# A change to a kernel

A Trainium2 kernel in raw Bass. Each change is traced through the code before it is run; then its result is given, and at the end why.

## The inputs

From the reference program:

~~~python
D_MODEL = 1024
BATCH = 1
SEQ = 1024
DEPTH = 1
DEC_BATCH = 1
DEC_SEQ = 1024
PAST_LEN = 128
N_RET_HEADS = 8
RET_QK_DIM = D_MODEL // 16
RET_V_DIM = D_MODEL // N_RET_HEADS
RET_QK = N_RET_HEADS * RET_QK_DIM
RET_V = N_RET_HEADS * RET_V_DIM
CHUNK = 128
ROPE_BASE = 10000.0
POOL_WINDOWS = (2, 4, 8, 16)
N_POOL_GROUPS = 4
POOL_WIDTH = D_MODEL // 2
POOL_GROUP_IN = POOL_WIDTH // N_POOL_GROUPS
POOL_GROUP_OUT = D_MODEL // N_POOL_GROUPS
D_FF = 128 * ((8 * D_MODEL // 3 + 127) // 128)
CONV_WIDTH = 3
N_MOD = 6
EPS = 1e-6
IN_WIDTH = 2 * RET_QK + 2 * RET_V + POOL_WIDTH + 2 * D_MODEL
IN_SPLITS = (RET_QK, 2 * RET_QK, 2 * RET_QK + RET_V, 2 * RET_QK + 2 * RET_V,
             2 * RET_QK + 2 * RET_V + POOL_WIDTH, 2 * RET_QK + 2 * RET_V + POOL_WIDTH + D_MODEL)
kernel_name = "gated_retention_pool_encoder"
_drawn_inputs = setup_inputs
def setup_inputs(seed: int = 0) -> dict:
    key = jax.random.key(seed)
    ks = jax.random.split(key, 24)
    f32 = jnp.float32
    nrm = lambda k, shape, scale: jax.random.normal(k, shape, f32) * scale
    base_logit = jnp.log(2.0 ** (5.0 + jnp.arange(N_RET_HEADS, dtype=f32)) - 1.0)
    return {
        "x_prompt": nrm(ks[0], (BATCH, SEQ, D_MODEL), 1.0),
        "x_sample": nrm(ks[1], (DEC_BATCH, DEC_SEQ, D_MODEL), 1.0),
        "c_prompt": nrm(ks[2], (BATCH, D_MODEL), 1.0),
        "c_sample": nrm(ks[3], (DEC_BATCH, D_MODEL), 1.0),
        "w_ada": nrm(ks[4], (DEPTH, D_MODEL, N_MOD * D_MODEL), D_MODEL ** -0.5),
        "b_ada": nrm(ks[5], (DEPTH, N_MOD * D_MODEL), 0.02),
        "g_mix": 1.0 + nrm(ks[6], (DEPTH, D_MODEL), 0.05),
        "w_in": nrm(ks[7], (DEPTH, D_MODEL, IN_WIDTH), D_MODEL ** -0.5),
        "ret_decay_f": base_logit[None, :] + nrm(ks[8], (DEPTH, N_RET_HEADS), 0.1),
        "ret_decay_b": base_logit[None, :] + nrm(ks[9], (DEPTH, N_RET_HEADS), 0.1),
        "ret_gn_gain": 1.0 + nrm(ks[10], (DEPTH, RET_V), 0.05),
        "w_pool_grp": nrm(ks[11], (DEPTH, N_POOL_GROUPS, POOL_GROUP_IN, POOL_GROUP_OUT), POOL_GROUP_IN ** -0.5),
        "pool_scale": 1.0 + nrm(ks[12], (DEPTH, D_MODEL), 0.1),
        "w_out": nrm(ks[13], (DEPTH, D_MODEL, D_MODEL), D_MODEL ** -0.5),
        "g_ffn": 1.0 + nrm(ks[14], (DEPTH, D_MODEL), 0.05),
        "w_up": nrm(ks[15], (DEPTH, D_MODEL, 2 * D_FF), D_MODEL ** -0.5),
        "conv_w": nrm(ks[16], (DEPTH, CONV_WIDTH, 2 * D_FF), CONV_WIDTH ** -0.5),
        "conv_b": nrm(ks[17], (DEPTH, 2 * D_FF), 0.02),
        "w_down": nrm(ks[18], (DEPTH, D_FF, D_MODEL), D_FF ** -0.5),
        "g_final": 1.0 + nrm(ks[19], (D_MODEL,), 0.05),
    }
def setup_inputs(seed=0):
    import zlib
    import numpy as np
    out = dict(_drawn_inputs(seed))
    spreads = {}
    factors = {'ret_gn_gain': 4.165, 'conv_b': 4.596}
    for name, (base, spread) in spreads.items():
        noise = np.random.default_rng([zlib.crc32(name.encode()), seed]).standard_normal(out[name].shape)
        drawn = base * np.exp(spread * noise) if base else spread * noise
        out[name] = __import__('jax').numpy.asarray(drawn.astype(out[name].dtype))
    for name, factor in factors.items():
        out[name] = (out[name] * factor).astype(out[name].dtype)
    return out
~~~

## The kernel

This version passes the check below. Parts that the changes do not touch are left out, as marked.

~~~python
import functools
import itertools
from contextlib import ExitStack
import numpy as np
import concourse.bass as bass
import concourse.mybir as mybir
F32 = mybir.dt.float32
F32R = mybir.dt.float32r
ACT = mybir.ActivationFunctionType
ALU = mybir.AluOpType
P = 128
D = 1024
S = 1024
KC = D // P
TT = S // P
HALF = 512
N_SEQ = 2
# ... lines 18 to 21 left out
FC = D_FF // P
CHUNK_PAIRS = FC // 2
POOL_W = 512
EPS = 1e-6
# ... lines 26 to 34 left out
C_ID = C_DIFN + P
# ... lines 36 to 40 left out
T_DK, T_DC, T_GAIN, T_PS, T_LGF, T_LGB, T_LGQ, T_POOL = 0, 4, 6, 8, 10, 12, 14, 16
T_BUILT = 16
T_ALL = T_BUILT + POOL_COLS
R_BADA, R_GMIX, R_GAIN, R_PS, R_GFFN, R_C, R_GFIN, R_ALL = 0, 48, 56, 64, 72, 80, 96, 104
ADA_RING = KC
ADA_COLS = 2 * D
# ... lines 47 to 51 left out
LATE_RING = 2
LATE_AT = ((0, 0, 0, 0, 2, 2), (2, 2, 2, 2, 2, 2), (2, 2, 2, 2, 2, 2), (2, 2, 0, 0, 0, 0))
OUT_UNIT_AT = (2, 4, 5)
KQ = KC // 2
SETS = FC
PRODUCTS = 7
# ... lines 58 to 62 left out
BANK_A, BANK_C = 2, 1
DOWN_BANK = (0, 2, 1, 3)
STEPS_DOWN = PRODUCTS * CHUNK_PAIRS
# ... lines 66 to 72 left out
RING = 8
OPEN_IN = (32, 32, 0, 0, 0, 0, 0, 0)
UP_LOADS = 4 * (SETS - 2)
LOADS = UP_LOADS + 2 * STEPS_DOWN
# ... lines 77 to 83 left out
NORM_AT = [m for m in range(3 * CHUNK_PAIRS + 7, STEPS_DOWN) if m % CHUNK_PAIRS not in (3, 4, 5, 6)][:20]
STAT_BANK, RSTD_BANK = (5, 1), (7, 3)
OUT_BANK = (2, 3, 0, 1)
OUT_STORED = PAIRS - 1
OUT_STEPS = PRODUCTS * PAIRS
OUT_LOADS = OUT_STEPS + PRODUCTS * OUT_STORED
# ... lines 90 to 95 stand in the diff
    TIMES = {"first": 1, "mix": PAIRS, "out": 1, "mid": 1, "ffn": 1, "swap": 1, "last": 1}
    def __init__(self, sem, setup=0, **per):
        self.sem, self.setup, self.per = sem, setup, per
    def at(self, where, n):
        region, seq, it = where
        base = self.setup + n
        for r, _ in self.ORDER[:self.ORDER.index((region, seq))]:
            base += sum(self.counts(r))
        return self.sem, base + sum(self.counts(region)[:it])
# ... lines 105 to 107 left out
STEPS = {
# ... lines 109 to 122 left out
SET_BANK = (0, 3, 0)
# ... lines 124 to 133 left out
def mix_slots():
    slots, before, held = {}, {}, {}
# ... lines 136 to 171 left out
    half = DK // 2
    inv = np.float32(10000.0) ** (-np.arange(half, dtype=np.float32) / np.float32(half))
    ang = np.arange(S, dtype=np.float32)[:, None] * inv[None, :].astype(np.float32)
    for col, f in ((C_COS, np.cos), (C_SIN, np.sin)):
# ... lines 176 to 193 left out
def encoder_program(nc, x, xt, vec, conv, w_ada, w_late, c_row, w_in, decay_f, decay_b, w_pool, w_out, w_up, w_down, consts, y):
    ctx = ExitStack()
    with ctx:
        def sb(name, shape, dt=F32, stack=ctx):
            return stack.enter_context(nc.sbuf_tensor(name, shape, dt))
        def sem(name):
            return ctx.enter_context(nc.semaphore(name))
        ps = ctx.enter_context(nc.psum_tensor("ps", [P, 4, 2 * HALF], F32))
        ps_row = ps[:, :, :].rearrange("p a b -> p (a b)")
        def at(name, kib, shape, dt=F32):
            return nc.alloc_sbuf_tensor_at(name, shape, dt, offset=FIXED + int(kib * 1024))
        cst = sb("cst", [P, C_ALL])
        ones = sb("ones", [P, P])
        vecT = sb("vecT", [P, R_ALL])
        convT = sb("convT", [P, 2 * FC, 4])
        modT = sb("modT", [P, N_SEQ, 48])
# ... lines 210 to 215 left out
        y_ms = sb("y_ms", [P, TT])
        y_rstd = sb("y_rstd", [P, TT])
# ... lines 218 to 223 left out
        ident = cst[:, C_ID:C_ID + P]
        xT = [at(f"xT{s}", (0, 112)[s], [P, KC, S]) for s in range(N_SEQ)]
# ... lines 226 to 281 left out
        y_sq = [[at(f"y_sq{s}_{half}", kib, [P, KC, HALF]) for half, kib in enumerate((180, (96, 0)[s]))]
                for s in range(N_SEQ)]
        y_diag = at("y_diag", 184, [P, S])
        y_row = at("y_row", 180, [P, S])
# ... lines 286 to 289 left out
        def tally(name, setup=0, **per):
            return Tally(sem(name), setup, **per)
# ... lines 292 to 344 left out
        t_hi = tally("t_hi_done", 0, mid=4)
        t_lo = tally("t_lo_done", 0, mid=4)
# ... lines 347 to 365 stand in the diff
        dec_done = tally("dec_done", 0, mix=2)
        wpool_in = tally("wpool_in", 0, mix=16)
# ... lines 368 to 395 left out
        ring_in = [tally(f"ring_in{r}", 0, mix=16 * sum((j + 6) % RING == r for j in range(MIX_LOADS)), out=16 * sum((j + 4) % RING == r for j in range(OUT_LOADS)),
                         ffn=OPEN_IN[r] + 16 * sum((j + 4) % RING == r for j in range(LOADS)))
# ... lines 398 to 416 left out
        a_lo = tally("a_lo_done", 0, out=OUT_STEPS, ffn=STEPS_DOWN)
        down_done = tally("down_done", 0, **{r: PRODUCTS * (n + 3) for r, n in STEPS_OF.items()})
        x_updated = tally("x_updated", 0, out=4 * PRODUCTS, ffn=4 * PRODUCTS)
# ... lines 420 to 524 left out
        def act_of(seq, m):
            return [act_ring[seq][:, m % ACT_RING, n, :] for n in range(2)]
        def bank_of_set(s):
# ... lines 528 to 537 stand in the diff
            return slice(n * HALF, (n + 1) * HALF)
        def slot_of(where, step):
            return place(where[0], step)[0]
        def filled(where, step):
            slot, turn = place(where[0], step)
            return full[slot].at(where, turn)
# ... lines 544 to 548 left out
        def sq_view(ap, n):
            return ap.rearrange("p (a b) -> p a b", a=n)
# ... lines 551 to 558 left out
        def _(sp):
            sp.dma_start(cst[:, C_ID:C_ID + P], consts[:, C_ID:C_ID + P]).then_inc(const_in, 16)
            sp.dma_start(vecT[:, :], vec).then_inc(vec_in, 16)
# ... lines 562 to 564 left out
            def early_tile(half, k):
                if half:
                    sp.wait_ge(ada_used, k + 1)
                cols = w_ada_v[:, k, 0:ADA_COLS].rearrange("p (a b) -> p a b", a=2)[:, :, half * HALF:(half + 1) * HALF]
# ... lines 569 to 716 left out
            def store_y(where, places, ready):
                seq = where[1]
                for half, d in places:
                    sp.wait_ge(*ready(half, d))
                    sp.dma_start(y[seq * D + d * P:seq * D + (d + 1) * P, half_of(half)],
                                 xT[seq][:, d, half_of(half)]).then_inc(y_out.sem, 16)
# ... lines 723 to 725 left out
            for seq in range(N_SEQ):
# ... lines 727 to 831 left out
                for j in range(LOADS):
# ... lines 833 to 836 left out
                    if seq == 0 and j == UP_LOADS + 40:
                        unit_store(CHUNK_PAIRS - 1)
                    if j % 8 == 4 and 12 <= j <= UP_LOADS + 4:
                        store_gated(where, (j - 12) // 8)
                    if j == UP_LOADS + 28:
# ... lines 842 to 853 stand in the diff
                pe.wait_ge(*mix_hi.at(where, q + 1))
                pe.wait_ge(*mix_lo.at(where, q + 1))
                return [mix_out(where[2], q)[:, n, :] for n in range(2)]
            def weight_piece(where, piece):
                q = PIECE_NO[piece]
                pe.wait_ge(*piece_hi.at(where, q + 1))
                pe.wait_ge(*piece_lo.at(where, q + 1))
                return [piece_slot(q)[:, n, :] for n in range(2)]
            def product(where, s, o):
                seq, w, i = where[1], weight_piece(where, ("set", s, o)), ORDER_UP[o]
                piece = PRODUCT_PIECE[i]
                bank = {0: bank_of_set(s), 1: BANK_A, 2: BANK_C, 3: BANK_C}.get(i, bank_of_set(s))
                for k in range(KQ):
                    high, low = hc_hi[seq][:, piece, k, :], hc_lo[seq][:, piece, k, :]
                    cols = slice(k * P, (k + 1) * P)
                    for n, (a, b) in enumerate(((w[0], high), (w[1], high), (w[0], low))):
                        ins = pe.matmul(ps_row[:, half_of(bank)], a[:, cols], b, start=i in (0, 1, 3) and k == 0 and n == 0,
                                        stop=k == KQ - 1 and n == 2, skip_group_check=True)
                ins.then_inc(product_done.sem, 1)
# ... lines 873 to 948 left out
            def opening_sets(where, mid):
                seq = where[1]
                def row(s, l, half, w, piece, piece_lo, k, passes, start, stop):
                    high, low = hc_hi[seq][:, piece, k, :], piece_lo[:, k, :]
                    cols = slice(k * P, (k + 1) * P)
# ... lines 954 to 976 left out
                def second_half(s, l, part, w, k):
                    piece, low = ((6, hc_hi[seq][:, 5, :, :]), (2, hc_lo[seq][:, 2, :, :]))[part]
# ... lines 979 to 992 left out
            def bank_free(where, n, j):
# ... lines 994 to 999 left out
                else:
                    pe.wait_ge(*x_updated.at(where, 4 * (n - 2) + j + 1))
# ... lines 1002 to 1008 stand in the diff
                    high, low = act_of(seq, m)
                    for j in range(4):
# ... lines 1011 to 1014 left out
                        bank = 4 * (n % 2) + DOWN_BANK[j]
                        for p, (a, b) in enumerate(((w[0], high), (w[1], high), (w[0], low))):
                            ins = pe.matmul(ps_row[:, half_of(bank)], a[:, j * P:(j + 1) * P], b,
                                            start=i in (0, 1, 3) and c == 0 and p == 0,
                                            stop=c == CHUNK_PAIRS - 1 and p == 2, skip_group_check=True)
                        if c == CHUNK_PAIRS - 1:
                            ins.then_inc(down_done.sem, 1)
                    if c < CHUNK_PAIRS - 1:
# ... lines 1023 to 1050 stand in the diff
                if half:
                    pe.wait_ge(*y_row_done.at(where, 1))
                pe.matmul(ps_row[:, half_of(Y_RSTD_BANK[where[0]])], ones[:, :], y_diag[:, half_of(half)],
                          start=True, stop=True).then_inc(y_spread.sem, 1)
            def turn(where, step, source):
                slot = slot_of(where, step)
                for t in range(TT):
                    ins = pe.transpose(ps[:, slot, t * P:(t + 1) * P], source(t), ident)
                ins.then_inc(full[slot].sem, 1)
            def spread_rstd(where, halves=(0, 1)):
                slot = slot_of(where, "R0")
                for b in halves:
                    pe.wait_ge(*diag_done.at(where, b + 1))
                    of_half = diag[1 if where[0] == "swap" else 0][:, b * HALF:(b + 1) * HALF]
                    pe.matmul(ps[:, slot, b * HALF:(b + 1) * HALF], ones[:, :], of_half,
                              start=True, stop=True).then_inc(full[slot].sem, 1)
# ... lines 1067 to 1093 left out
            def first_qkv(where, pre):
                count, seq = [0], where[1]
                def qkv_step(w, k, t):
                    slot = (1, 2, 3, 0)[t // 2]
# ... lines 1098 to 1245 left out
            for seq in range(N_SEQ):
                kT, tokb, kdp, merged, qT, qdT = mix_buffers[seq][:6]
                pre = ("swap", 0, 0) if seq else first
                for pr in range(PAIRS):
# ... lines 1250 to 1282 left out
                    def branch_b(h):
                        slot = slot_of(where, f"BB{h}")
# ... lines 1285 to 1324 left out
                for n in range(PRODUCTS):
                    out_product(("out", seq, 0), n)
                mid = ("mid", seq, 0)
                where = ("ffn", seq, 0)
                opening_sets(where, mid)
                for s in range(2, SETS):
                    ordinary_set(where, s)
# ... lines 1332 to 1339 stand in the diff
                _, seq, pr = where
                kind, n, o = mix_kind(pr, q)
# ... lines 1342 to 1347 left out
                act.activation(mix_out(pr, q)[:, 0, :], mix_raw(mix_load(pr, q)), ACT.Copy).then_inc(mix_hi.sem, 1)
# ... lines 1349 to 1352 left out
            def copy_qkv(where, o):
# ... lines 1354 to 1360 left out
                act.activation(dst, sq_view(ps[:, Q_SLOT[ORDER_UP[o]], :], 4), ACT.Copy).then_inc(q_copied.sem, 1)
            def copy_unit(where, s, o):
# ... lines 1363 to 1376 left out
                bank = BANK_C if o == 1 else SET_BANK[s]
# ... lines 1378 to 1452 left out
            def t_piece_high(where, n):
# ... lines 1454 to 1457 left out
                if seq and n == 0:
                    act.wait_ge(*y_stat.at(("swap", 0, 0), 2))
                elif seq and n == 1:
                    act.wait_ge(*y_out.at(("swap", 0, 0), 16 * 2 * KC))
                piece, source = t_source(seq, n)
                act.activation(piece[0], source, ACT.Copy).then_inc(h_hi.sem, 1)
            def square_x(where, t):
# ... lines 1465 to 1468 left out
                act.activation(x_spare[:, t % 2, :] if seq else x_tile(seq, t), x_tile(seq, t), ACT.Square,
                               scale=D ** -0.5, accum_out=x_ms[:, t:t + 1]).then_inc(x_squared.sem, 1)
            def load_x(seq, t):
                act.dma_start(x_tile(seq, t), x[seq * S + t * P:seq * S + (t + 1) * P, :]).then_inc(x_in[t].sem, 16)
            def load_turned(k):
                act.dma_start(xT[1][:, k, :], xt[D + k * P:D + (k + 1) * P, :]).then_inc(xt_in[k].sem, 16)
            def square_y(where, half, d):
                seq = where[1]
                act.wait_ge(*x_updated.at(("ffn", seq, 0), x_final(half, d)))
                n = d if half else (d + 4) % KC
                act.activation(y_sq[seq][half][:, n, :], xT[seq][:, d, half_of(half)], ACT.Square,
                               scale=D ** -0.5).then_inc(y_squared.sem, 1)
            def take_y_row(where, half):
# ... lines 1482 to 1490 stand in the diff
                               ps[:, slot_of(where, "R0"), half_of(half)], ACT.Copy).then_inc(rrow_done.sem, 1)
            def modulate_piece(where, seq, shift, scale, i):
                k, begin, end = pieces[where[0]][i]
                act.wait_ge(*tn_done.at(where, i + 1))
                a, b = modT[:, seq, scale + k:scale + k + 1], modT[:, seq, shift + k:shift + k + 1]
                at_k = xT[seq][:, k, begin:end]
                act.activation(h_plain(0, k, begin, end), wide(at_k, begin, end), ACT.Identity, bias=b, scale=a)
                act.activation(at_k, at_k, ACT.Identity, bias=b, scale=a).then_inc(hf_done.sem, 1)
            def piece_high(where, q):
# ... lines 1500 to 1512 left out
                act.activation(piece_slot(q)[:, 0, :], piece_raw(q), ACT.Copy).then_inc(piece_hi.sem, 1)
            def square_mid(mid, seq, half, d):
                n = d if half else (d + 4) % KC
                act.wait_ge(*x_updated.at(("out", seq, 0), x_final(half, d)))
                act.activation(sq[seq][n][:, half_of(half)], xT[seq][:, d, half_of(half)], ACT.Square,
                               scale=D ** -0.5).then_inc(sq_done.sem, 1)
# ... lines 1519 to 1645 left out
            for seq in range(N_SEQ):
# ... lines 1647 to 1799 left out
                for m in range(4, STEPS_DOWN):
# ... lines 1801 to 1820 left out
                    if n == 5 and 6 < c:
                        square_y(end, 0, c - 3)
                    if n == 6 and 4 <= c < 8:
                        square_y(end, 0, c - 4)
                    if seq == 1 and n == 2 and 4 <= c < 8:
                        square_y(end, 1, c - 4)
                if seq == 0:
# ... lines 1828 to 1838 stand in the diff
                _, seq, pr = where
                kind, n, o = mix_kind(pr, q)
# ... lines 1841 to 1847 left out
                if ORDER_UP[o] == 0:
                    pool.wait_ge(*ring_loaded(where, loads[1]))
                    pool.wait_ge(*ring_loaded(where, loads[2]))
                    pool.tensor_tensor(a21, a21, a22, ALU.add).then_inc(mix_summed.sem, 1)
# ... lines 1852 to 1861 left out
            def inverse_root(dst, src):
                return pool.tensor_tensor(dst, src, mhalf[:, 0:src.shape[1]], ALU.pow)
            def silu_of_rows(seq):
                rows = late_rows[seq][0][:, :]
                pool.wait_ge(sil_tanh, 2 + seq)
                pool.tensor_tensor(rows, rows, silu_row[seq][:, :], ALU.mult).then_inc(sil_rows, 1)
                pool.wait_ge(sil_rows, seq + 1)
                pool.tensor_tensor(silu_row[seq][:, :], silu_row[seq][:, :], rows, ALU.add).then_inc(sil_step, 1)
            def rstd_of_x(where):
                pool.wait_ge(*x_squared.at(where, TT))
                pool.tensor_scalar(x_ms[:, :], x_ms[:, :], EPS, None, ALU.add).then_inc(x_eps.sem, 1)
                pool.wait_ge(*x_eps.at(where, 1))
                inverse_root(rstd[:, :], x_ms[:, :]).then_inc(rstd_done.sem, 1)
            def add_squares(where, half, dst, other, n):
                pool.wait_ge(*squared(where, half, other))
                if n:
                    pool.wait_ge(*low_sums(where, half, n))
                a, b = (y_sq[where[1]][half][:, d, :] for d in (dst, other))
                pool.tensor_tensor(a, a, b, ALU.add).then_inc(y_low.sem, 1)
            def rstd_of_y(where, half):
                pool.wait_ge(*y_msq.at(where, half + 1))
                inverse_root(y_rstd[:, 4 * half:4 * half + 4],
                             y_ms[:, 4 * half:4 * half + 4]).then_inc(y_rstd_done.sem, 1)
            def squares_of_y(where, half, sums):
                for n, dst, other in sums:
# ... lines 1887 to 1895 stand in the diff
                pool.tensor_tensor(piece_slot(q)[:, 1, :], piece_raw(q), piece_slot(q)[:, 0, :].bitcast(F32),
                                   ALU.subtract).then_inc(piece_lo.sem, 1)
# ... lines 1898 to 1902 left out
                if ORDER_UP[o] == 0:
                    pool.wait_ge(*ring_loaded(where, before + 1))
                    pool.wait_ge(*ring_loaded(where, before + 2))
                    pool.tensor_tensor(a21, a21, a22, ALU.add).then_inc(up_sum.sem, 1)
# ... lines 1907 to 1916 left out
            def out_low(where, m):
                high, low = out_piece(m)
                pool.wait_ge(*out_hi.at(where, m + 1))
                pool.tensor_tensor(low, ring_slot(out_load_of(m)), high.bitcast(F32), ALU.subtract).then_inc(out_lo.sem, 1)
            def low_squares(mid, half, which=range(3)):
                before = sq_done.at(mid, 0 if half else 4)
                for n in which:
# ... lines 1924 to 1926 left out
                    dst, other = (sq[mid[1]][i][:, half_of(half)] for i in (0, n + 1))
# ... lines 1928 to 1939 left out
            for seq in range(N_SEQ):
# ... lines 1941 to 1947 left out
                for pr in range(PAIRS):
                    pair = ("mix", seq, pr)
                    for q in range((6 if seq else 4) if pr == 0 else 0, MIX_PIECES[pr]):
                        at_q = mix_kind(pr, q)
                        mix_low(pair, q)
                        if at_q in (("set", 1, 6), ("set", 2, 3)):
# ... lines 1954 to 1957 left out
                            inverse_root(grs[:, :], veps[:, :]).then_inc(grs_done.sem, 1)
# ... lines 1959 to 1968 left out
                for half in range(2):
                    pool.wait_ge(*msq_done.at(mid, half + 1))
                    inverse_root(rstd[:, 4 * half:4 * half + 4], msq[:, 4 * half:4 * half + 4]).then_inc(rstd_done.sem, 1)
# ... lines 1972 to 1979 left out
                for q in range(8, len(PIECES)):
                    piece_low(where, q)
                    m = q - OPEN_PIECES - UP_PIECES
                    if seq == 0 and m == 28:
                        rstd_of_x(end)
# ... lines 1985 to 1999 stand in the diff
            def step(ins):
                ins.then_inc(table_step, 1)
                steps[0] += 1
                dve.wait_ge(table_step, steps[0])
# ... lines 2004 to 2011 stand in the diff
                dve.tensor_tensor(sq_view(y_diag[:, half_of(half)], 4), ident.unsqueeze(1).to_broadcast([P, 4, P]),
                                  y_rstd[:, 4 * half:4 * half + 4].unsqueeze(2).to_broadcast([P, 4, P]),
# ... lines 2014 to 2029 stand in the diff
                    if b == 0 or where[0] != "swap":
                        dve.wait_ge(*rstd_done.at(where, b + 1))
                    dve.tensor_tensor(sq_view(dst[:, b * HALF:(b + 1) * HALF], 4), ident.unsqueeze(1).to_broadcast([P, 4, P]),
                                      rstd[:, 4 * b:4 * b + 4].unsqueeze(2).to_broadcast([P, 4, P]),
                                      ALU.mult).then_inc(diag_done.sem, 1)
            def norm_scale(where, seq, factor, i):
                k, begin, end = pieces[where[0]][i]
                dve.wait_ge(*xt_in[k].at(where, 16))
                at_k = xT[seq][:, k, begin:end]
                dve.tensor_tensor(at_k, at_k, factor[:, begin:end], ALU.mult).then_inc(tn_done.sem, 1)
            def norm_low(where, seq, i):
                k, begin, end = pieces[where[0]][i]
# ... lines 2042 to 2044 left out
                dve.tensor_tensor(h_plain(1, k, begin, end), wide(xT[seq][:, k, begin:end], begin, end),
                                  h_plain(0, k, begin, end).bitcast(F32), ALU.subtract).then_inc(hlo_done.sem, 1)
# ... lines 2047 to 2055 left out
            def square_sum(mid, seq, half, n):
                dst, other = (0, 4 + n) if half else ((4, 5), (4, 6), (4, 7), (0, 4))[n]
# ... lines 2058 to 2069 left out
            def mean_square(mid, half):
                dve.wait_ge(*stat_summed.at(mid, half + 1))
                col = STAT_BANK[half] * HALF
# ... lines 2073 to 2294 left out
            for seq in range(N_SEQ):
# ... lines 2296 to 2731 left out
                side_before(where, SETS - 1, 1)
                side_after(where, SETS - 1, 1)
# ... lines 2734 to 2739 stand in the diff
                    if 5 <= m < 9:
                        gated_sums(where, CHUNK_PAIRS - 1, (m - 5,))
                    if seq == 0 and 10 <= m < 14:
# ... lines 2743 to 2748 stand in the diff
                        i = NORM_AT.index(m)
                        if i == 0:
                            norm_scale(end, 1, rrow[1][:, :], 0)
                        elif i == 19:
                            norm_low(end, 1, 9)
                        elif i % 2:
# ... lines 2755 to 2770 stand in the diff
    from concourse.bass_utils import run_bass_kernel_spmd
    x = np.concatenate([np.asarray(x_prompt), np.asarray(x_sample)], 0).reshape(N_SEQ, S, D)
# ... lines 2773 to 2798 left out
~~~

## The check

Each version is built for the chip and then run in the instruction-level simulator with its race detector on. The run must end, and the outputs must be finite and agree with the reference within bounds. A version can fail by a data race, a semaphore race, a deadlock, NaN or inf, wrong values, a read of memory that it has not written, or a refusal by the build. The simulator fills memory that was never written with NaN and refuses most reads of bytes that still belong to an earlier tile.

## Change 1, to the kernel above

~~~diff
--- before.py
+++ after.py
@@ -90,6 +90,9 @@
 STEPS_OF = {"out": PAIRS, "ffn": CHUNK_PAIRS}
 GATE_OF = {"out": 16, "ffn": 40}
 Y_STAT_BANK, Y_RSTD_BANK = {"swap": 0, "last": 4}, {"swap": 1, "last": 5}
+LAST_STEPS = (CHUNK_PAIRS - 3, CHUNK_PAIRS - 2, CHUNK_PAIRS - 1)
+QUARTER = HALF // 2
+QUARTER_STAT, QUARTER_ROW = (6, 6), (4, 5)
 class Tally:
     ORDER = (("first", 0), ("mix", 0), ("out", 0), ("mid", 0), ("ffn", 0), ("swap", 0), ("mix", 1), ("out", 1),
              ("mid", 1), ("ffn", 1), ("last", 1))
@@ -347,19 +350,20 @@
         tn_done = tally("tn_done", 0, first=KC + 4, swap=KC + 2)
         hf_done = tally("h_full_done", 0, first=KC + 4, swap=KC + 2)
         hlo_done = tally("h_lo_done", 0, first=KC + 4, swap=KC + 2)
-        y_squared = tally("y_squared", 0, swap=2 * KC, last=2 * KC)
-        y_low = tally("y_sum_low", 0, swap=11, last=10)
-        y_gained = tally("y_times_gain", 0, last=4)
-        y_low_scaled = tally("y_scaled_by_pool", 0, last=4)
-        y_stat = tally("y_stat_summed", 0, swap=2, last=2)
-        y_msq = tally("y_msq_done", 0, swap=2, last=2)
-        y_rstd_done = tally("y_rstd_done", 0, swap=2, last=2)
-        y_diag_done = tally("y_diag_done", 0, swap=2, last=2)
-        y_spread = tally("y_rstd_spread", 0, swap=2, last=2)
-        y_row_done = tally("y_row_done", 0, swap=2, last=1)
+        y_squared = tally("y_squared", 0, swap=2 * KC, last=KC + 4 + 8)
+        y_low = tally("y_sum_low", 0, swap=11, last=6 + 5)
+        y_paired = sem("y_squares_paired")
+        y_gained = tally("y_times_gain", 0, last=6)
+        y_low_scaled = tally("y_scaled_by_pool", 0, last=3 + 6)
+        y_stat = tally("y_stat_summed", 0, swap=2, last=3)
+        y_msq = tally("y_msq_done", 0, swap=2, last=3)
+        y_rstd_done = tally("y_rstd_done", 0, swap=2, last=3)
+        y_diag_done = tally("y_diag_done", 0, swap=2, last=3)
+        y_spread = tally("y_rstd_spread", 0, swap=2, last=3)
+        y_row_done = tally("y_row_done", 0, swap=2, last=3)
         x_eps = tally("x_plus_eps", 0, first=2, swap=1)
-        y_scaled = tally("y_scaled", 0, swap=2 * KC, last=4 + KC)
-        y_out = tally("y_out", 0, swap=16 * 2 * KC, last=16 * 2 * KC)
+        y_scaled = tally("y_scaled", 0, swap=2 * KC, last=5 + 10)
+        y_out = tally("y_out", 0, swap=16 * 2 * KC, last=16 * (KC + 7))
         pair_set = tally("pair_set", 0, mix=1)
         dec_based = tally("dec_based", 0, mix=1)
         dec_arg = tally("dec_arg", 0, mix=2)
@@ -528,10 +532,28 @@
             return 3 if s % 2 else 0
         def squared(where, half, n):
             if where[0] == "last":
-                return y_squared.at(where, {(1, 0): 0, (0, 0): 4, (0, 1): 4, (1, 1): 8}[half, n // 4] + n + 1)
+                return y_squared.at(where, {(1, 0): 0, (0, 0): 4, (0, 1): 4}[half, n // 4] + n + 1)
             return y_squared.at(where, KC * half + n + 1)
         def low_sums(where, half, n):
             return y_low.at(where, n + ((3, 0) if where[0] == "last" else (0, 7))[half])
+        def quarter_done(q, j):
+            return down_done.at(("ffn", 1, 0), (PRODUCTS - 1) * (CHUNK_PAIRS + 3) + LAST_STEPS[0] + 4 * q + j + 1)
+        def quarter_x(q, j):
+            return x_updated.at(("ffn", 1, 0), 4 * (PRODUCTS - 1) + 4 * q + j + 1)
+        def quarter_squared(q, d):
+            return y_squared.at(("last", 1, 0), KC + 4 + 4 * q + d - 4 + 1)
+        def quarter_low(n):
+            return y_low.at(("last", 1, 0), 6 + n)
+        def of_last(sums, q):
+            return sums.at(("last", 1, 0), 1 + q + 1)
+        def quarter_scaled(n):
+            return y_scaled.at(("last", 1, 0), 5 + n)
+        def quarter_low_scaled(n):
+            return y_low_scaled.at(("last", 1, 0), 3 + n)
+        def quarter_of(q):
+            return slice(HALF + q * QUARTER, HALF + (q + 1) * QUARTER)
+        def of_quarter(q):
+            return slice(q * QUARTER, (q + 1) * QUARTER)
         def x_final(half, d):
             return {(1, 0): 4, (0, 0): 20, (0, 1): 16, (1, 1): 24}[half, d // 4] + d % 4 + 1
         def half_of(n):
@@ -842,12 +864,27 @@
                         store_gated(where, CHUNK_PAIRS - 1)
                     ring_load(where, j)
             def ready_at_end(half, d):
-                if half:
-                    return y_scaled.at(last, 4 + d + 1)
-                return y_scaled.at(last, d + 1) if d < 4 else y_low_scaled.at(last, d - 3)
+                return y_scaled.at(last, d + 1) if d < 5 else y_low_scaled.at(last, d - 4)
+            def store_quarter(q, begin, end):
+                rows = y[D + begin * P:D + end * P, quarter_of(q)].rearrange("(d p) n -> p d n", p=P)
+                sp.dma_start(rows, xT[1][:, begin:end, quarter_of(q)]).then_inc(y_out.sem, 16)
             last = ("last", 1, 0)
-            store_y(last, [(0, d) for d in (4, 5, 0, 1, 6, 2, 3, 7)] + [(1, d) for d in range(KC)], ready_at_end)
-            sp.wait_ge(*y_out.at(("last", 1, 0), 16 * 2 * KC))
+            store_y(last, [(0, d) for d in (0, 5, 1, 2, 6, 3, 4, 7)], ready_at_end)
+            sp.wait_ge(*quarter_scaled(5))
+            store_quarter(0, 3, KC)
+            sp.wait_ge(*quarter_low_scaled(3))
+            store_quarter(0, 0, 3)
+            sp.wait_ge(*quarter_scaled(7))
+            store_quarter(1, 3, 5)
+            sp.wait_ge(*quarter_low_scaled(5))
+            store_quarter(1, 0, 2)
+            sp.wait_ge(*quarter_scaled(9))
+            store_quarter(1, 5, 7)
+            sp.wait_ge(*quarter_scaled(10))
+            store_quarter(1, 7, KC)
+            sp.wait_ge(*quarter_low_scaled(6))
+            store_quarter(1, 2, 3)
+            sp.wait_ge(*y_out.at(("last", 1, 0), 16 * (KC + 7)))
         @block.tensor
         def _(pe):
             def mix_weights(where, q):
@@ -1002,7 +1039,8 @@
             def down_product(where, n):
                 seq, i = where[1], ORDER_DOWN[n]
                 end = ("last", 1, 0) if seq else ("swap", 0, 0)
-                for c in range(CHUNK_PAIRS):
+                ends = n == PRODUCTS - 1 and seq == 1
+                for c in range(LAST_STEPS[0] if ends else CHUNK_PAIRS):
                     m = n * CHUNK_PAIRS + c
                     w = weight_piece(where, ("down", n, c))
                     pe.wait_ge(*a_lo.at(where, m + 1))
@@ -1023,28 +1061,52 @@
                         ins.then_inc(down_done.sem, 1)
                     if n == 2 and c == 8 and seq == 0:
                         spread_rstd(end)
+                    if n == 6 and seq == 1 and c == 5:
+                        statistics_of_y(end, 0)
                     if n == 6 and seq == 1 and c == 7:
-                        statistics_of_y(end, 0)
-                    if n == 6 and seq == 1 and c == 9:
                         spread_y(end, 0)
+                if ends:
+                    last_steps(where, n)
+            def last_steps(where, n):
+                seq = where[1]
+                steps = []
+                for c in LAST_STEPS:
+                    m = n * CHUNK_PAIRS + c
+                    w = weight_piece(where, ("down", n, c))
+                    pe.wait_ge(*a_lo.at(where, m + 1))
+                    high, low = act_of(seq, m)
+                    steps += [(w[0], high), (w[1], high), (w[0], low)]
+                for q, j in itertools.product(range(2), range(4)):
+                    begin = (4 * (n % 2) + DOWN_BANK[j]) * HALF + q * QUARTER
+                    for p, (a, b) in enumerate(steps):
+                        ins = pe.matmul(ps_row[:, begin:begin + QUARTER], a[:, j * P:(j + 1) * P], b[:, of_quarter(q)],
+                                        start=False, stop=p == len(steps) - 1, skip_group_check=True)
+                    ins.then_inc(down_done.sem, 1)
+                    if (q, j) == (1, 2):
+                        pe.wait_ge(*quarter_low(4))
+                        statistics_of_quarter(0, 0).then_inc(y_stat.sem, 1)
+            def statistics_of_quarter(q, slot):
+                for t in range(2):
+                    col = (QUARTER_STAT[q] + (t if q else 0)) * HALF + (8 if q else t)
+                    at_t = slice(q * QUARTER + t * P, q * QUARTER + (t + 1) * P)
+                    ins = pe.matmul(ps_row[:, col:col + 1], y_sq[1][1][:, slot, at_t], ones[:, 0:1],
+                                    start=slot == 0, stop=q == 0 or slot == KC - 1)
+                return ins
+            def spread_quarter(q):
+                pe.wait_ge(*of_last(y_diag_done, q))
+                begin = QUARTER_ROW[q] * HALF
+                pe.matmul(ps_row[:, begin:begin + QUARTER], ones[:, :], y_diag[:, quarter_of(q)],
+                          start=True, stop=True).then_inc(y_spread.sem, 1)
             def statistics_of_y(where, half):
-                at_end = half == 1 and where[0] == "last"
-                slots = (0, 4, 5, 6, 7) if at_end else (0, 2, 4, 6) if half else (0,)
-                if at_end:
-                    pe.wait_ge(*y_row_done.at(where, 1))
-                def column(n, t):
-                    col = (4 + t) * HALF + 4 if at_end else Y_STAT_BANK[where[0]] * HALF + 4 * half + t
-                    return pe.matmul(ps_row[:, col:col + 1], y_sq[where[1]][half][:, n, t * P:(t + 1) * P], ones[:, 0:1],
-                                     start=n == 0, stop=n == slots[-1])
-                if at_end:
-                    for n in slots:
-                        pe.wait_ge(*(squared(where, half, n) if n else low_sums(where, half, 3)))
-                        for t in range(4):
-                            ins = column(n, t)
+                slots = (0, 2, 4, 6) if half else (0,)
+                if where[0] == "last":
+                    pe.wait_ge(y_paired, 4)
                 else:
                     pe.wait_ge(*low_sums(where, half, 4 if half else 7))
-                    for t, n in itertools.product(range(4), slots):
-                        ins = column(n, t)
+                for t, n in itertools.product(range(4), slots):
+                    col = Y_STAT_BANK[where[0]] * HALF + 4 * half + t
+                    ins = pe.matmul(ps_row[:, col:col + 1], y_sq[where[1]][half][:, n, t * P:(t + 1) * P], ones[:, 0:1],
+                                    start=n == 0, stop=n == slots[-1])
                 ins.then_inc(y_stat.sem, 1)
             def spread_y(where, half):
                 pe.wait_ge(*y_diag_done.at(where, half + 1))
@@ -1332,8 +1394,15 @@
                 for n in range(PRODUCTS):
                     down_product(where, n)
             last = ("last", 1, 0)
-            statistics_of_y(last, 1)
-            spread_y(last, 1)
+            pe.wait_ge(*quarter_low(5))
+            statistics_of_quarter(1, 0)
+            for slot in (5, 6, 7):
+                pe.wait_ge(*quarter_squared(1, slot))
+                ins = statistics_of_quarter(1, slot)
+            ins.then_inc(y_stat.sem, 1)
+            spread_quarter(0)
+            pe.wait_ge(*y_row_done.at(last, 1))
+            spread_quarter(1)
         @block.scalar
         def _(act):
             def mix_high(where, q):
@@ -1482,9 +1551,19 @@
                 act.wait_ge(*y_spread.at(where, half + 1))
                 act.activation(y_row[:, half_of(half)], ps_row[:, half_of(Y_RSTD_BANK[where[0]])],
                                ACT.Copy).then_inc(y_row_done.sem, 1)
-            def gain_y(where, d):
-                at_d = xT[where[1]][:, d, half_of(0)]
+            def gain_y(where, half, d):
+                at_d = xT[where[1]][:, d, half_of(half)]
+                act.wait_ge(*squared(where, half, d if half else (d + 4) % KC))
                 act.activation(at_d, at_d, ACT.Copy, scale=vecT[:, R_GFIN + d:R_GFIN + d + 1]).then_inc(y_gained.sem, 1)
+            def square_quarter(q, j):
+                act.wait_ge(*quarter_x(q, j))
+                act.activation(y_sq[1][1][:, 4 + j, of_quarter(q)], xT[1][:, 4 + j, quarter_of(q)], ACT.Square,
+                               scale=D ** -0.5).then_inc(y_squared.sem, 1)
+            def take_quarter_row(q):
+                begin = QUARTER_ROW[q] * HALF
+                act.wait_ge(*of_last(y_spread, q))
+                act.activation(y_row[:, quarter_of(q)], ps_row[:, begin:begin + QUARTER],
+                               ACT.Copy).then_inc(y_row_done.sem, 1)
             def row_factors(where, half):
                 act.wait_ge(*filled(where, f"R{half}"))
                 act.activation(rrow[1 if where[0] == "swap" else 0][:, half_of(half)],
@@ -1828,11 +1907,15 @@
                     for q in range(3):
                         mix_high(("mix", 1, 0), q)
                 else:
-                    for d in range(4, KC):
-                        gain_y(end, d)
+                    for d in range(5, KC):
+                        gain_y(end, 0, d)
                     take_y_row(end, 0)
-                    for d in range(4, KC):
-                        square_y(end, 1, d)
+                    for d in range(3):
+                        gain_y(end, 1, d)
+                    for q, j in itertools.product(range(2), range(4)):
+                        square_quarter(q, j)
+                    take_quarter_row(0)
+                    take_quarter_row(1)
         @block.gpsimd
         def _(pool):
             def mix_low(where, q):
@@ -1887,9 +1970,24 @@
                     add_squares(where, half, dst, other, n)
             def scale_low(where, d):
                 pool.wait_ge(*y_row_done.at(where, 1))
-                pool.wait_ge(*y_gained.at(where, d - 3))
+                pool.wait_ge(*y_gained.at(where, d - 4))
                 at_d = xT[where[1]][:, d, half_of(0)]
                 pool.tensor_tensor(at_d, at_d, y_row[:, half_of(0)], ALU.mult).then_inc(y_low_scaled.sem, 1)
+            def add_quarter(q, slot):
+                pool.wait_ge(*quarter_squared(q, slot))
+                if q == 0 and slot > 4:
+                    pool.wait_ge(*quarter_low(slot - 4))
+                a, b = (y_sq[1][1][:, n, of_quarter(q)] for n in (0, slot))
+                pool.tensor_tensor(a, a, b, ALU.add).then_inc(y_low.sem, 1)
+            def rstd_of_quarter(q):
+                pool.wait_ge(*of_last(y_msq, q))
+                cols = slice(4 + 2 * q, 6 + 2 * q)
+                inverse_root(y_rstd[:, cols], y_ms[:, cols]).then_inc(y_rstd_done.sem, 1)
+            def scale_low_quarter(q, d):
+                pool.wait_ge(*of_last(y_row_done, q))
+                pool.wait_ge(*y_gained.at(("last", 1, 0), 3 + d + 1))
+                at_d = xT[1][:, d, quarter_of(q)]
+                pool.tensor_tensor(at_d, at_d, y_row[:, quarter_of(q)], ALU.mult).then_inc(y_low_scaled.sem, 1)
             Y_SUMS = ((0, 0, 1), (1, 2, 3), (2, 0, 2), (3, 4, 5), (4, 0, 4), (5, 6, 7), (6, 0, 6))
             def piece_low(where, q):
                 pool.wait_ge(*piece_hi.at(where, q + 1))
@@ -1985,15 +2083,25 @@
                     if m in (64, 66, 71):
                         at_m = (64, 66, 71).index(m)
                         squares_of_y(end, 0, ((0, 0, 1), (1, 2, 3), (2, 0, 2))[at_m:at_m + 1])
-                    if m >= 73:
+                    if seq == 0 and m >= 73:
                         squares_of_y(end, 0, ((3, 4, 5), (4, 6, 7), (5, 4, 6), (6, 0, 4))[m - 73:m - 72])
+                    if seq == 1 and m == STEPS_DOWN - 2:
+                        rstd_of_y(end, 0)
                     if seq == 1 and m in (28, 31, 34):
                         squares_of_y(end, 1, Y_SUMS[(m - 28) // 3:(m - 28) // 3 + 1])
             last = ("last", 1, 0)
-            rstd_of_y(last, 0)
-            for d in range(4, KC):
-                scale_low(last, d)
-            rstd_of_y(last, 1)
+            scale_low(last, 5)
+            add_quarter(0, 4)
+            scale_low(last, 6)
+            for slot in range(5, KC):
+                add_quarter(0, slot)
+            add_quarter(1, 4)
+            rstd_of_quarter(0)
+            scale_low(last, 7)
+            scale_low_quarter(0, 0)
+            rstd_of_quarter(1)
+            for q, d in ((0, 1), (0, 2), (1, 0), (1, 1), (1, 2)):
+                scale_low_quarter(q, d)
         @block.vector
         def _(dve):
             steps = [0]
@@ -2004,8 +2112,7 @@
             def mean_of_y(where, half):
                 dve.wait_ge(*y_stat.at(where, half + 1))
                 col = Y_STAT_BANK[where[0]] * HALF + 4 * half
-                sums = ps_row[:, 4 * HALF + 4::HALF] if half and where[0] == "last" else ps_row[:, col:col + 4]
-                dve.tensor_scalar(y_ms[:, 4 * half:4 * half + 4], sums, EPS,
+                dve.tensor_scalar(y_ms[:, 4 * half:4 * half + 4], ps_row[:, col:col + 4], EPS,
                                   None, ALU.add).then_inc(y_msq.sem, 1)
             def diagonal_of_y(where, half):
                 dve.wait_ge(*y_rstd_done.at(where, half + 1))
@@ -2014,16 +2121,44 @@
                                   ALU.mult).then_inc(y_diag_done.sem, 1)
             def scale_y(where, half, ds):
                 seq = where[1]
-                from_bank = half == 1 and where[0] == "last"
-                if from_bank:
-                    dve.wait_ge(*y_spread.at(where, 2))
-                else:
-                    dve.wait_ge(*y_row_done.at(where, half + 1))
-                factor = ps_row[:, half_of(Y_RSTD_BANK[where[0]])] if from_bank else y_row[:, half_of(half)]
+                dve.wait_ge(*y_row_done.at(where, half + 1))
                 for d in ds:
                     at_d = xT[seq][:, d, half_of(half)]
-                    dve.scalar_tensor_tensor(at_d, at_d, vecT[:, R_GFIN + d:R_GFIN + d + 1], factor,
+                    dve.scalar_tensor_tensor(at_d, at_d, vecT[:, R_GFIN + d:R_GFIN + d + 1], y_row[:, half_of(half)],
                                              ALU.mult, ALU.mult).then_inc(y_scaled.sem, 1)
+            def pair_squares(n):
+                dst, other = ((4, 5), (6, 7), (4, 6), (0, 4))[n]
+                if n < 2:
+                    dve.wait_ge(*squared(("last", 1, 0), 0, other))
+                else:
+                    dve.wait_ge(y_paired, n)
+                if n == 3:
+                    dve.wait_ge(*low_sums(("last", 1, 0), 0, 3))
+                a, b = (y_sq[1][0][:, i, :] for i in (dst, other))
+                dve.tensor_tensor(a, a, b, ALU.add).then_inc(y_paired, 1)
+            def update_quarter(q, j):
+                dve.wait_ge(*quarter_done(q, j))
+                begin = DOWN_BANK[j] * HALF + q * QUARTER
+                at_x, gate = xT[1][:, 4 + j, quarter_of(q)], GATE_OF["ffn"] + 4 + j
+                dve.scalar_tensor_tensor(at_x, ps_row[:, begin:begin + QUARTER], modT[:, 1, gate:gate + 1], at_x,
+                                         ALU.mult, ALU.add).then_inc(x_updated.sem, 1)
+            def mean_of_quarter(q):
+                dve.wait_ge(*of_last(y_stat, q))
+                col = QUARTER_STAT[q] * HALF
+                sums = ps_row[:, col + 8::HALF] if q else ps_row[:, col:col + 2]
+                dve.tensor_scalar(y_ms[:, 4 + 2 * q:6 + 2 * q], sums, EPS, None, ALU.add).then_inc(y_msq.sem, 1)
+            def diagonal_of_quarter(q):
+                dve.wait_ge(*of_last(y_rstd_done, q))
+                dve.tensor_tensor(sq_view(y_diag[:, quarter_of(q)], 2), ident.unsqueeze(1).to_broadcast([P, 2, P]),
+                                  y_rstd[:, 4 + 2 * q:6 + 2 * q].unsqueeze(2).to_broadcast([P, 2, P]),
+                                  ALU.mult).then_inc(y_diag_done.sem, 1)
+            def scale_quarter(q, ds):
+                dve.wait_ge(*of_last(y_spread, q))
+                begin = QUARTER_ROW[q] * HALF
+                for d in ds:
+                    at_d = xT[1][:, d, quarter_of(q)]
+                    dve.scalar_tensor_tensor(at_d, at_d, vecT[:, R_GFIN + d:R_GFIN + d + 1],
+                                             ps_row[:, begin:begin + QUARTER], ALU.mult, ALU.mult).then_inc(y_scaled.sem, 1)
             def diagonal(where, halves=(0, 1)):
                 dst = diag_mid if where[0] == "mid" else diag[1 if where[0] == "swap" else 0]
                 for b in halves:
@@ -2734,6 +2869,9 @@
                 end = ("last", 1, 0) if seq else ("swap", 0, 0)
                 for m in range(4, STEPS_DOWN):
                     n, c = m // CHUNK_PAIRS, m % CHUNK_PAIRS
+                    if seq and m == STEPS_DOWN - 1:
+                        mean_of_y(end, 0)
+                        diagonal_of_y(end, 0)
                     act_low(where, m)
                     if m == 4:
                         gated(where, SETS - 1)
@@ -2743,6 +2881,11 @@
                         unit_sum(CHUNK_PAIRS - 1, m - 10)
                     if n and 3 <= c < 7:
                         update_x(where, n - 1, c - 3)
+                    if seq and n == PRODUCTS - 1 and c == 6:
+                        pair_squares(0)
+                    if seq and n == PRODUCTS - 1 and c == 7:
+                        for i in range(1, 4):
+                            pair_squares(i)
                     if seq == 0 and m == 31:
                         diagonal(end)
                     if seq == 0 and m in NORM_AT:
@@ -2755,16 +2898,29 @@
                             norm_scale(end, 1, rrow[1][:, :], (i + 1) // 2)
                         else:
                             norm_low(end, 1, i // 2 - 1)
-                if seq:
-                    mean_of_y(end, 0)
-                    diagonal_of_y(end, 0)
-                for j in range(4):
+                for j in range(4) if seq == 0 else ():
                     update_x(where, PRODUCTS - 1, j)
             last = ("last", 1, 0)
-            scale_y(last, 0, range(4))
-            mean_of_y(last, 1)
-            diagonal_of_y(last, 1)
-            scale_y(last, 1, range(KC))
+            scale_y(last, 0, (0,))
+            update_quarter(0, 0)
+            scale_y(last, 0, (1,))
+            update_quarter(0, 1)
+            scale_y(last, 0, (2,))
+            update_quarter(0, 2)
+            update_quarter(0, 3)
+            scale_y(last, 0, (3,))
+            update_quarter(1, 0)
+            scale_y(last, 0, (4,))
+            update_quarter(1, 1)
+            update_quarter(1, 2)
+            mean_of_quarter(0)
+            update_quarter(1, 3)
+            diagonal_of_quarter(0)
+            mean_of_quarter(1)
+            scale_quarter(0, (3, 4))
+            diagonal_of_quarter(1)
+            scale_quarter(0, (5, 6, 7))
+            scale_quarter(1, range(3, KC))
 def kernel(x_prompt, x_sample, c_prompt, c_sample, w_ada, b_ada, g_mix, w_in, ret_decay_f, ret_decay_b,
            ret_gn_gain, w_pool_grp, pool_scale, w_out, g_ffn, w_up, conv_w, conv_b, w_down, g_final):
     import concourse.bacc as bacc
~~~

### Trace

1. Hunks in order.
 - Constants: LAST_STEPS = (8, 9, 10) since CHUNK_PAIRS = 11, QUARTER = 256, statistics in bank 6, rows in banks 4 and 5.
 - Tallies: `last` counts change for twelve semaphores; `y_paired` is new.
 - Helpers: `quarter_*`, `of_last`, two slices.
 - SP: eight half-0 stores, then seven quarter stores.
 - PE: steps 8 to 10 of seq 1's last product run as quarters; statistics of half 0 move to c = 5, the spread to c = 7.
 - ACT: `gain_y` by half, `square_quarter`, `take_quarter_row`.
 - Pool: quarter sums, roots and scalings.
 - DVE: `pair_squares`, quarter update, mean, diagonal and scale; the old tail is removed.

2. Do the counts agree?
 - `y_squared`: 4 (half 1, d 0–3) + 8 (half 0) + 8 quarters = 20 = KC+4+8. `quarter_squared(1,7)` asks 12+4+3+1 = 20.
 - `y_low`: 3 at m = 28, 31, 34, then 3 at 64, 66, 71, then four q=0 sums and one q=1 sum: 11 = 6+5.
 - `y_gained`: d 5–7, then 0–2: 6. `scale_low(5)` asks 1; the last quarter asks 6.
 - `y_stat`, `y_msq`, `y_rstd_done`, `y_diag_done`, `y_spread` and `y_row_done` each get one half and two quarters: 3.
 - `y_scaled`: 5 + 5 + 5 = 15. `y_low_scaled`: 3 + 6 = 9. `y_out`: 8 + 7 stores.
 These all match.

3. `down_done` declares 7·14 = 98 for ffn. The last product of seq 1 now gives 8 + 8 = 16, so the real end is 100. `quarter_done(1,3)` asks 84+8+4+3+1 = 100. Is a later base spoilt? Its tally names only `out` and `ffn`, and only `last` follows. `x_updated` likewise ends at 32 against 28, and `quarter_x(1,3)` asks 24+8. Only DVE increments it, in order, so neither excess moves a later wait.

4. Accumulation. Steps c = 0..7 write the four banks 0, 2, 1, 3 (n = 6 is even). `start=False` in `last_steps` therefore adds onto set bits, nine matmuls per quarter. Each operand slices `b[:, of_quarter(q)]` and writes columns q·256 onward of the same bank, so the sums are complete.

5. Pairing of half 0. `pair_squares(0)` adds slot 5 into 4 after squares through n = 5; (1) adds 7 into 6; (2) waits `y_paired` 2; (3) waits 3 and `low_sums` 3, then adds 4 into 0. Pool's three sums put slots 0–3 into 0. PE waits `y_paired` 4 and reads slot 0, so all eight squares are counted.

6. Could moving the statistics to c = 5 deadlock? PE finishes step 71 and waits for DVE at m = 73. That needs `square_y` d = 3 at ACT's m = 73, which needs the update at DVE's m = 72. Pool's third sum follows only piece 71. The act and piece ring depths, and the lead of ACT's piece conversion, are left out. DVE starting at m = 4 fits a ring of at least four acts, and the old wait at c = 7 already needed Pool's piece 76 with step 73 done, so at least three pieces can be ahead. No printed cycle appears, though this step stays partly unseen.

7. The spread at c = 7 waits for the diagonal that DVE makes at m = 76, before `act_low(76)`. Pool gives the root after piece 75. Step 73 is complete by then, so acts 74 and 75 and piece 75 fit the depths of step 6. Then `last_steps` begins; act 76 is produced after the diagonal. This closes.

8. Tail order.
 - DVE updates q=0; ACT squares; Pool sums to `y_low` 10; PE at (1,2) passes and issues the q=0 statistics; DVE, having done update (1,2), reads the mean.
 - Pool's `add_quarter(1,4)` needs only update (1,0), then the root.
 - PE's q=1 statistics need updates (1,1) to (1,3). `mean_of_quarter(1)` is after update (1,3).
 - Pool's `scale_low_quarter(0,0)` needs ACT's row 0, whose spread PE issues after the q=1 statistics; root 1 follows, then `diagonal_of_quarter(1)`.
 There is no cycle.

9. Overlays. `y_row` at 180 KiB covers half-0 square slots 0 and 1; `y_diag` at 184 covers slots 2 and 3. The diagonal at m = 76 follows pair 3, which waited for Pool's third sum, the last reader of slot 2, itself behind the second, the last reader of slot 3. `take_y_row` overwrites slot 0 after `y_spread`, issued behind the PE read of slot 0; matmuls complete in order. Quarter rows land in slot 1, read last by Pool's first sum. All are ordered.

10. In-place x. `gain_y` waits for the square of its column. `scale_quarter(0, ...)` follows `y_spread` 2, hence q=0's squares; q=1 follows `y_spread` 3. `add_quarter(0,4)` has no wait for half 1's early sums, but Pool waited for `y_low` 5 at m = 71, which covers all three.
 `update_quarter` reads x that DVE wrote earlier. Pair 1 had waited for the squares that follow product 5's updates, so those writes are complete.

11. PSUM bytes. Bank 4 column 0–3 is read by `mean_of_y` before the diagonal chain that leads to `spread_quarter(0)`. Bank 5 is guarded by `pe.wait_ge(*y_row_done.at(last, 1))`. The q=1 statistics use column 8 of banks 6 and 7; q=0 uses columns 0 and 1 of bank 6. A `start` clears bits, not data, so q=0's sums survive, and q=1's two groups sit in different banks.

12. PSUM banks. Does anything share a bank with no order? PE at (1,0) writes bank 0 columns 256–511 without waiting for `update_quarter(0,0)`, which reads columns 0–255. PE's q=1 slot 0 writes bank 6 column 8 with only `quarter_low(5)` behind it, which does not follow `mean_of_quarter(0)`. ACT's quarter row and DVE's scale both read bank 4 after `y_spread` 2. The Trainium skill's PSUM page says two engines in one bank and quadrant collide on silicon, even at disjoint columns. The bytes are disjoint, or both accesses are reads. Each PE quarter is nine 256-column matmuls, so bank 0 is rewritten three quarters after its signal, leaving the reads a wide gap; the shared reads of bank 4 have no such gap. Whether the detector works by bank or by bytes is not printed.

13. Operands are legal: each DVE instruction has at most one PSUM tensor input, Pool touches only SBUF, and the mean's stepped slice from 3080 has two elements (3080 and 3592). Stores cover d 0–7 of both quarters, each after its producer's count.

14. Counts, byte order and wait chains all close. The riskiest access is the q=1 matmul beside a q=0 read in the same bank, closed only by disjoint columns; the earlier PE stall at c = 5 is second. A pass is the likelier forecast, with a bank conflict as the main alternative.

Verdict before the run: it passes the check (chance of passing: 62 in 100).

### Result

The version failed with a data race.

~~~text
PsumBankConflict: PSUM bank conflict (core 0): PE WRITE(ps) and the earlier DVE READ(ps) both use PSUM bank 0, partitions 0-31, and nothing orders them: the earlier instruction is DVE instruction #2104 and engine PE is only synchronized with DVE instructions through #2102.
Prior Instruction I-29117 : DVE TensorScalarPtr wait:S[down_done]>=289 out=[dt.float32@xT1_50_set+4608:[[8192, 128], [1, 256]]] in=[dt.float32@ps_set:[[4096, 128], [1, 256]], dt.float32@modT_set+92:[[96, 128], [1, 1]], dt.float32@xT1_50_set+4608:[[8192, 128], [1, 256]]] op0=AluOpType.mult reverse0=False op1=AluOpType.add reverse1=False apply_transpose=False is_tensor_scalar_addr=False is_scalar_tensor_tensor=True is_tensor_tensor_scan=False negate_second_output=False  update:S[x_updated]++1
Current Instruction I-17149 :  PE Matmult out=[dt.float32@ps_set+256:[[4096, 128], [1, 256]]] in=[dt.float32r@act_ring1_129_set+2304:[[4096, 128], [1, 256]], dt.float32r@f_w_115_set+3072:[[5120, 128], [1, 128]]] start_tensor_calc=False stop_tensor_calc=False tile_size=(128, 128) tile_position=(0, 0) 
~~~

## Trying a fix

Step 12 found it: the DVE read waiting for 289 is `update_quarter(0, 0)`, bank 0 columns 0–255; the PE write at 256 is quarter (1, 0). PE needs `quarter_x(0, j)`. Step 12's bank 6 and bank 4 pairs also need waits, on `y_msq` and `y_row_done`.

~~~diff
--- before.py
+++ after.py
@@ -1079,4 +1079,6 @@
                 for q, j in itertools.product(range(2), range(4)):
                     begin = (4 * (n % 2) + DOWN_BANK[j]) * HALF + q * QUARTER
+                    if q:
+                        pe.wait_ge(*quarter_x(0, j))
                     for p, (a, b) in enumerate(steps):
                         ins = pe.matmul(ps_row[:, begin:begin + QUARTER], a[:, j * P:(j + 1) * P], b[:, of_quarter(q)],
@@ -1396,4 +1398,5 @@
             last = ("last", 1, 0)
             pe.wait_ge(*quarter_low(5))
+            pe.wait_ge(*of_last(y_msq, 0))
             statistics_of_quarter(1, 0)
             for slot in (5, 6, 7):
@@ -2154,5 +2157,5 @@
                                   ALU.mult).then_inc(y_diag_done.sem, 1)
             def scale_quarter(q, ds):
-                dve.wait_ge(*of_last(y_spread, q))
+                dve.wait_ge(*of_last(y_row_done, q))
                 begin = QUARTER_ROW[q] * HALF
                 for d in ds:
~~~

Each second-quarter write now follows the DVE read of its bank, the q=1 statistics follow the q=0 mean, and DVE reads a row bank only after ACT has copied it. No count changes. Every awaited increment depends only on earlier PE work, and row 0 needs no later DVE scaling, so no cycle appears. A second race in the new tail, or one resting on left-out lines, remains the risk. Chance of passing: 84 in 100.

The patched version passed the check.

The run confirms that the reported pair is ordered, with no further fault in the check; it was not run on a chip. The fault is cured, and the split into quarters is kept. The waits on `y_msq` and `y_row_done` were not tested alone. At j = 3 the new wait is redundant, because `quarter_low(4)` already covers it. Among what is given up is the overlap of ACT's copy and DVE's scaling of one row bank.

## Why change 1 failed

The Trainium skill's PSUM page makes bank × quadrant the unit that two engines must not share at once, reads against reads included, and the message applies the bank to disjoint columns. Before the change each bank of the last product was written whole and signalled once, and `bank_free` waits, in its printed branch, for the `x_updated` of the product two earlier, which used the same bank. On a chip an overlap raises `PSUM_COLLISION` and can corrupt the read; nothing in the failing code prevents it, though whether the times meet is not run.

The trace in hindsight. Step 12 had the reported pair and the page's rule, then excused the pair by "a wide gap" and disjoint columns. Time is not order: DVE issues `scale_y(last, 0, (0,))` first, which waits for `y_row_done`, so the read can slip. Step 12 was right that the detector's unit was not printed; the bank × quadrant of the rule it had recalled was the unit to apply. Step 14 repeats the error with "closed only by disjoint columns".

Step 12 named only j = 0. The pairs for j = 1 and 2 were open too; (1, 3) follows `quarter_low(4)`, hence all quarter-0 updates.

Its other suspicions were also unordered in the failing version: the q=1 statistics against `mean_of_quarter(0)` in bank 6, and ACT with DVE reading one row bank. The patched version orders both; neither was run as a separate failure.

To carry over. When a change splits a PSUM bank's work into column pieces and signals after the first, check that TensorE waits for the reader before it writes the next piece: disjoint columns or a long gap are no order, since the unit is bank × quadrant. The same unit holds for any two of TensorE, ScalarE and VectorE, two readers included.
